# A change to a kernel

A Trainium2 kernel in Tile for eight cores. Each change is traced through the code before it is run; then its result is given, and at the end why.

## The inputs

From the reference program:

~~~python
D_MODEL = 1024
BATCH = 1
SEQ = 512
DEPTH = 1
MIX_WIDTH = D_MODEL
CONV_WIDTH = D_MODEL // 2
CONV_GROUPS = 8
CONV_GROUP_DIM = CONV_WIDTH // CONV_GROUPS
CONV_KSIZE = 31
GMLP_WIDTH = MIX_WIDTH - CONV_WIDTH
GMLP_HEADS = 8
GMLP_HEAD_DIM = GMLP_WIDTH // GMLP_HEADS
CHUNK = 128
N_GROUPS = 4
EXPERTS_PER_GROUP = 8
N_EXPERTS = N_GROUPS * EXPERTS_PER_GROUP
TOP_K_INNER = 2
D_EXPERT = D_MODEL // 4
N_MOD = 6
EPS = 1e-6
kernel_name = "hybrid_conv_gmlp_hmoe_block"
_drawn_inputs = setup_float32
def setup_float32(seed: int = 0) -> dict:
    key = jax.random.key(0)
    ks = jax.random.split(key, 24)
    f32 = jnp.float32
    L, D = DEPTH, D_MODEL
    n = lambda k, shape, s: jax.random.normal(k, shape, f32) * s
    return {
        "x": n(ks[0], (BATCH, SEQ, D), 1.0),
        "c": n(ks[1], (BATCH, D), 1.0),
        "w_ada": n(ks[2], (L, D, N_MOD * D), 0.5 * D ** -0.5),
        "b_ada": n(ks[3], (L, N_MOD * D), 0.01),
        "g_mix": 1.0 + n(ks[4], (L, D), 0.02),
        "w_in": n(ks[5], (L, D, 2 * MIX_WIDTH), D ** -0.5),
        "conv_w": n(ks[6], (L, CONV_KSIZE, CONV_WIDTH), CONV_KSIZE ** -0.5),
        "conv_b": n(ks[7], (L, CONV_WIDTH), 0.01),
        "conv_ln_g": 1.0 + n(ks[8], (L, CONV_GROUPS, CONV_GROUP_DIM), 0.02),
        "conv_ln_b": n(ks[9], (L, CONV_GROUPS, CONV_GROUP_DIM), 0.01),
        "sgu_ln_g": 1.0 + n(ks[10], (L, GMLP_HEADS, GMLP_HEAD_DIM), 0.02),
        "sgu_ln_b": n(ks[11], (L, GMLP_HEADS, GMLP_HEAD_DIM), 0.01),
        "sgu_w": n(ks[12], (L, GMLP_HEADS, CHUNK, CHUNK), CHUNK ** -0.5),
        "sgu_b": 1.0 + n(ks[13], (L, GMLP_HEADS, CHUNK), 0.1),
        "w_out": n(ks[14], (L, MIX_WIDTH, D), MIX_WIDTH ** -0.5),
        "g_ffn": 1.0 + n(ks[15], (L, D), 0.02),
        "w_coarse": n(ks[16], (L, D, N_GROUPS), D ** -0.5),
        "b_coarse": n(ks[17], (L, N_GROUPS), 0.01),
        "w_fine": n(ks[18], (L, N_GROUPS, D, EXPERTS_PER_GROUP), D ** -0.5),
        "b_fine": n(ks[19], (L, N_GROUPS, EXPERTS_PER_GROUP), 0.01),
        "w_gate": n(ks[20], (L, N_EXPERTS, D, D_EXPERT), D ** -0.5),
        "w_up": n(ks[21], (L, N_EXPERTS, D, D_EXPERT), D ** -0.5),
        "w_down": n(ks[22], (L, N_EXPERTS, D_EXPERT, D), D_EXPERT ** -0.5),
        "g_final": 1.0 + n(ks[23], (D,), 0.02),
    }
def setup_float32(seed=0):
    import zlib
    import numpy as np
    out = dict(_drawn_inputs(seed))
    spreads = {}
    factors = {'b_ada': 4.465,
     'g_mix': 7.957,
     'conv_b': 8.0,
     'conv_ln_g': 8.0,
     'conv_ln_b': 64.0,
     'sgu_ln_g': 8.0,
     'sgu_ln_b': 8.0,
     'sgu_b': 3.194,
     'g_ffn': 5.961,
     'b_coarse': 8.0,
     'b_fine': 8.0,
     'g_final': 8.541}
    for name, (base, spread) in spreads.items():
        noise = np.random.default_rng([zlib.crc32(name.encode()), seed]).standard_normal(out[name].shape)
        drawn = base * np.exp(spread * noise) if base else spread * noise
        out[name] = __import__('jax').numpy.asarray(drawn.astype(out[name].dtype))
    for name, factor in factors.items():
        out[name] = (out[name] * factor).astype(out[name].dtype)
    return out
def setup_inputs():
    return {k: jnp.asarray(v).astype(jnp.bfloat16) for k, v in setup_float32(0).items()}
~~~

## The kernel

This version passes the check below.

~~~python
from concourse import mybir
import concourse.bass as bass
F32 = mybir.dt.float32
BF = mybir.dt.bfloat16
F16 = mybir.dt.float16
ALU = mybir.AluOpType
ACT = mybir.ActivationFunctionType
AX = mybir.AxisListType
GROUPS = [list(range(8))]
ALL8 = ("core_a", "core_b", "hbm")
EPS = 1e-6
W = 96
WIN = (0, 32, 128, 160)
CAP = 32
FULL = 50
WIDE = 1.3359375
def input_shard_spec():
    return {
        "c": (None, ALL8),
        "w_ada": (None, ALL8, None),
        "conv_w": (None, None, ALL8),
        "conv_b": (None, ALL8),
        "conv_ln_g": (None, ALL8, None),
        "conv_ln_b": (None, ALL8, None),
        "sgu_ln_g": (None, ALL8, None),
        "sgu_ln_b": (None, ALL8, None),
        "sgu_w": (None, ALL8, None, None),
        "sgu_b": (None, ALL8, None),
    }
def kernel(tc, ins, outs):
    nc = tc.nc
    with tc.sbuf_pool(name="sb", bufs=1) as P, tc.psum_pool(name="ps", bufs=8) as PP:
        with tc.manual_schedule(engines={mybir.EngineType.PE, mybir.EngineType.Activation, mybir.EngineType.DVE, mybir.EngineType.SP}):
            body(tc, nc, P, PP, ins, outs)
def body(tc, nc, P, PP, ins, outs):
    V, A, T, G, SP = nc.vector, nc.scalar, nc.tensor, nc.gpsimd, nc.sync
    def ps(shape, dt=F32):
        return PP.tile(shape, dt, name="ps", tag="p")
    def exchange(dst, src, stream, **pattern):
        with tc.collective(replica_groups=GROUPS, shared_outs=[dst], sems=1, stream=stream) as cc:
            (r,) = cc.sems
            inc = cc.remote_dma_broadcast_einops(dst, src, remote_sem=r, **pattern)
            cc.wait_inc(r, inc, acquire=[dst])
    def after(later, first):
        tc.add_manual_dep(later.ins, first.ins.name, mybir.DependencyInfo(mybir.DependencyClass.Sync, mybir.DependencyReason.DATA), reason="order")
    c_sb = P.tile([128, 1], BF, name="c_sb")
    SP.dma_start(out=c_sb[:], in_=ins["c"][0].unsqueeze(1))
    ada = P.tile([128, 6144], BF, name="ada", tag="t4")
    SP.dma_start(out=ada[:, 0:2048], in_=ins["w_ada"][0, :, 0:2048])
    stA = P.tile([128, 128], BF, name="stA")
    A.dma_start(out=stA[0:48, :], in_=ins["b_ada"][0].rearrange("(a b) -> a b", b=128))
    A.dma_start(out=stA[48:56, :], in_=ins["g_mix"][0].rearrange("(a b) -> a b", b=128))
    x_sb = P.tile([128, 4, 1024], BF, name="x_sb", tag="t1")
    xv = ins["x"][0].rearrange("(a p) d -> p a d", p=128)
    for h in range(2):
        SP.dma_start(out=x_sb[:, 2 * h:2 * h + 2, :], in_=xv[:, 2 * h:2 * h + 2, :])
    identf = P.tile([128, 128], F32, name="identf")
    V.memset(identf[:], 1.0)
    G.affine_select(out=identf[:], in_=identf[:], pattern=[[1, 128]], compare_op=ALU.is_equal, fill=0.0, base=0, channel_multiplier=-1)
    stB = P.tile([128, 128], BF, name="stB")
    V.memset(stB[:], 0.0)
    G.dma_start(out=stB[0:31, 0:64], in_=ins["conv_w"][0])
    sw = P.tile([128, 128], BF, name="sw")
    G.dma_start(out=sw[:], in_=ins["sgu_w"][0, 0])
    betab = P.tile([128, 64], BF, name="betab")
    G.dma_start(out=betab[:], in_=ins["sgu_ln_b"][0, 0].partition_broadcast(128))
    sb_row = P.tile([1, 128], BF, name="sb_row")
    G.dma_start(out=sb_row[:], in_=ins["sgu_b"][0])
    cb_row = P.tile([1, 64], BF, name="cb_row")
    G.dma_start(out=cb_row[:], in_=ins["conv_b"][0:1, :])
    G.dma_start(out=stB[31:32, 0:64], in_=ins["conv_ln_g"][0])
    G.dma_start(out=stB[32:33, 0:64], in_=ins["conv_ln_b"][0])
    G.dma_start(out=stB[31:32, 64:128], in_=ins["sgu_ln_g"][0])
    stC = P.tile([8, 128], BF, name="stC")
    brow = P.tile([1, 36], BF, name="brow")
    gfr = P.tile([64, 1024], BF, name="gfr")
    sg = P.tile([128, 1], F32, name="sg")
    A.activation(sg[:], c_sb[:], ACT.Sigmoid)
    A.dma_start(out=stC[:], in_=ins["g_ffn"][0].rearrange("(a b) -> a b", b=128))
    A.dma_start(out=brow[:, 0:4], in_=ins["b_coarse"][0:1, :])
    A.dma_start(out=brow[:, 4:36], in_=ins["b_fine"][0:1].rearrange("o g e -> o (g e)"))
    ones = P.tile([128, 128], BF, name="ones")
    V.memset(ones[:], 1.0)
    wz = P.tile([128, 512], BF, name="wz")
    V.memset(wz[:], 0.0)
    def warm(n):
        p = ps([128, 512])
        for i in range(n):
            T.matmul(p[:], lhsT=wz[:, 0:128], rhs=wz[:], start=True, stop=True)
    warm(8)
    mhalf = P.tile([128, 4], F32, name="mhalf")
    V.memset(mhalf[:], -0.5)
    ident = P.tile([128, 128], BF, name="ident")
    V.tensor_copy(out=ident[:], in_=identf[:])
    ca = P.tile([128, 1], F32, name="ca")
    V.tensor_tensor(out=ca[:], in0=sg[:], in1=c_sb[:], op=ALU.mult)
    chl = P.tile([128, 2], BF, name="chl")
    V.tensor_copy(out=chl[:, 0:1], in_=ca[:])
    V.tensor_tensor(out=chl[:, 1:2], in0=ca[:], in1=chl[:, 0:1], op=ALU.subtract)
    stp = ps([128, 56], BF)
    T.transpose(stp[:], stA[0:56, :], ident[0:56, 0:56])
    cols1 = P.tile([128, 56], F32, name="cols1")
    V.tensor_copy(out=cols1[:], in_=stp[:])
    ident16 = P.tile([128, 128], F16, name="ident16")
    V.tensor_copy(out=ident16[:], in_=identf[:])
    ident2 = P.tile([128, 64], F32, name="ident2")
    V.tensor_tensor(out=ident2[:], in0=identf[:, 0:64], in1=identf[:, 64:128], op=ALU.add)
    def partial_mm(lo, n, name):
        p = ps([128, n, 2])
        for m in range(n):
            T.matmul(p[:, m, :], lhsT=ada[:, (lo + m) * 128:(lo + m + 1) * 128], rhs=chl[:], start=True, stop=True)
        return p
    def partial_send(p, n, name, stream):
        mine = P.tile([128, n], F32, name=name + "_mine")
        red = V.tensor_reduce(out=mine[:], in_=p[:], axis=AX.X, op=ALU.add)
        every = P.tile([128, 8, n], F32, name=name + "_every")
        exchange(every[:], mine[:], stream, repeat="R p m -> S p R m")
        return every, red
    def partial_sum(every, lo, n, name):
        mod = P.tile([128, n], F32, name=name)
        V.tensor_reduce(out=mod[:], in_=every[:].rearrange("p r m -> p m r"), axis=AX.X, op=ALU.add)
        V.tensor_tensor(out=mod[:], in0=mod[:], in1=cols1[:, lo:lo + n], op=ALU.add)
        return mod
    pmod1 = partial_mm(0, 16, "mod1")
    every1, red1 = partial_send(pmod1, 16, "mod1", "s0")
    pid = SP.partition_id()
    vpid = V.partition_id()
    wi = P.tile([128, 8, 4, 64], BF, name="wi", tag="u0")
    wiv = ins["w_in"][0].rearrange("(k p) (s c) -> p k s c", p=128, s=4)
    for slot, s in ((0, 0), (1, 1), (2, 3), (3, 2)):
        d = SP.dma_start(out=wi[:, :, slot, :], in_=wiv[:, :, s, bass.ds(pid * 64, 64)])
        if slot == 1:
            after(d, red1)
    SP.dma_start(out=ada[:, 2048:6144], in_=ins["w_ada"][0, :, 2048:6144])
    wrb = P.tile([128, 8, 36], BF, name="wrb")
    wo = P.tile([128, 8, 1024], BF, name="wo", tag="wo")
    wg = P.tile([128, 4, 8, 256], BF, name="wg")
    wu = P.tile([128, 4, 8, 256], BF, name="wu")
    wd = P.tile([128, 4, 2, 1024], BF, name="wd")
    SP.dma_start(out=wrb[:, :, 0:4], in_=ins["w_coarse"][0].rearrange("(k p) g -> p k g", p=128))
    for g in range(4):
        SP.dma_start(out=wrb[:, :, 4 + 8 * g:12 + 8 * g], in_=ins["w_fine"][0, g].rearrange("(k p) e -> p k e", p=128))
    wo_d, ex_d = [], []
    SP.dma_start(out=gfr[:], in_=ins["g_final"][:].partition_broadcast(64))
    for h in range(2):
        wo_d.append(SP.dma_start(out=wo[64 * h:64 * h + 64], in_=ins["w_out"][0, 512 * h:512 * h + 512].rearrange("(r p) n -> p r n", p=64)))
    for e in range(4):
        ex_d.append(SP.dma_start(out=wg[:, e], in_=ins["w_gate"][0, bass.ds(pid + 8 * e, 1)].rearrange("e (k p) f -> p (e k) f", p=128)))
        ex_d.append(SP.dma_start(out=wu[:, e], in_=ins["w_up"][0, bass.ds(pid + 8 * e, 1)].rearrange("e (k p) f -> p (e k) f", p=128)))
        ex_d.append(SP.dma_start(out=wd[:, e], in_=ins["w_down"][0, bass.ds(pid + 8 * e, 1)].rearrange("e (k p) f -> p (e k) f", p=128)))
    xT = P.tile([128, 8, 512], BF, name="xT", tag="t2")
    ssx = P.tile([128, 4], F32, name="ssx")
    junk = P.tile([128, 2, 1024], BF, name="junk", tag="u1")
    def xsq(a, eng):
        if eng is A:
            A.activation(junk[:, 0, :], x_sb[:, a, :], ACT.Square, accum_out=ssx[:, a:a + 1])
        else:
            eng.scalar_tensor_tensor(out=junk[:, 1, :], in0=x_sb[:, a, :], scalar=1.0, in1=x_sb[:, a, :], op0=ALU.mult, op1=ALU.mult, accum_out=ssx[:, a:a + 1])
    vx = P.tile([128, 4], F32, name="vx")
    rsx = P.tile([128, 4], F32, name="rsx")
    rsb = P.tile([128, 512], F32, name="rsb")
    def xT_half(h):
        for kk in range(2):
            p = ps([128, 4, 256], BF)
            for j in range(4):
                for a in range(2):
                    T.transpose(p[:, j, a * 128:(a + 1) * 128], x_sb[:, 2 * h + a, (4 * kk + j) * 128:(4 * kk + j + 1) * 128], ident[:])
            if kk:
                A.copy(xT[:, 4 * kk:4 * kk + 4, h * 256:(h + 1) * 256], p[:])
            else:
                V.tensor_copy(out=xT[:, 4 * kk:4 * kk + 4, h * 256:(h + 1) * 256], in_=p[:])
    def x_rs(h):
        c = slice(2 * h, 2 * h + 2)
        V.tensor_scalar(vx[:, c], ssx[:, c], 1.0 / 1024, EPS, op0=ALU.mult, op1=ALU.add)
        G.tensor_tensor(out=rsx[:, c], in0=vx[:, c], in1=mhalf[:, 0:2], op=ALU.pow)
    def x_rsb(h):
        prb = ps([128, 256])
        for a in range(2):
            T.matmul(prb[:, a * 128:(a + 1) * 128], lhsT=rsx[:, 2 * h + a:2 * h + a + 1].to_broadcast([128, 128]), rhs=identf[:], start=True, stop=True)
        A.copy(rsb[:, 256 * h:256 * h + 256], prb[:])
    xsq(0, A)
    warm(2)
    xT_half(0)
    warm(4)
    xsq(1, V)
    xsq(2, A)
    xT_half(1)
    warm(4)
    x_rs(0)
    mod1 = partial_sum(every1, 0, 16, "mod1")
    s1 = P.tile([128, 8], F32, name="s1")
    V.scalar_tensor_tensor(out=s1[:], in0=mod1[:, 8:16], scalar=1.0, in1=cols1[:, 48:56], op0=ALU.add, op1=ALU.mult)
    sh1 = P.tile([128, 8, 2], BF, name="sh1")
    V.tensor_copy(out=sh1[:, :, 0], in_=mod1[:, 0:8])
    V.tensor_tensor(out=sh1[:, :, 1], in0=mod1[:, 0:8], in1=sh1[:, :, 0], op=ALU.subtract)
    whl = P.tile([128, 8, 2, 256], BF, name="whl", tag="t3")
    wiF = wi[:].rearrange("p k s c -> p k (s c)")
    cz = P.tile([128, 2], F32, name="cz")
    def w_hi(eng, t, k):
        cs = slice(t * 128, (t + 1) * 128)
        if eng is A:
            A.activation(whl[:, k, 0, cs], wiF[:, k, cs], ACT.Copy, scale=s1[:, k:k + 1])
        else:
            V.tensor_scalar(whl[:, k, 0, cs], wiF[:, k, cs], s1[:, k:k + 1], None, op0=ALU.mult)
    def w_lo(eng, t, k):
        cs = slice(t * 128, (t + 1) * 128)
        eng.scalar_tensor_tensor(out=whl[:, k, 1, cs], in0=wiF[:, k, cs], scalar=s1[:, k:k + 1], in1=whl[:, k, 0, cs], op0=ALU.mult, op1=ALU.subtract)
    def w_lo_pool(t):
        cs = slice(t * 128, (t + 1) * 128)
        tmp = P.tile([128, 3, 128], F32, name=f"wtmp{t}")
        G.tensor_tensor(out=tmp[:], in0=wiF[:, 5:8, cs], in1=s1[:, 5:8].unsqueeze(2).to_broadcast([128, 3, 128]), op=ALU.mult)
        G.tensor_tensor(out=whl[:, 5:8, 1, cs], in0=tmp[:], in1=whl[:, 5:8, 0, cs], op=ALU.subtract)
    w_hi(V, 0, 5)
    w_hi(V, 0, 0)
    for k in range(5):
        if k < 4:
            w_hi(V, 0, k + 1)
        w_lo(V, 0, k)
    w_hi(A, 0, 6)
    w_hi(A, 0, 7)
    w_lo_pool(0)
    def zc(t):
        pc = ps([128, 2])
        for k in range(8):
            T.matmul(pc[:], lhsT=wiF[:, k, t * 128:(t + 1) * 128], rhs=sh1[:, k, :], start=(k == 0), stop=(k == 7))
        return pc
    def zmm(t, h):
        p = ps([128, 256])
        for k in range(8):
            for hl in range(2):
                T.matmul(p[:], lhsT=whl[:, k, hl, t * 128:(t + 1) * 128], rhs=xT[:, k, 256 * h:256 * h + 256], start=(k == 0 and hl == 0), stop=(k == 7 and hl == 1))
        return p
    yc = P.tile([128, 544], F16, name="yc")
    V.memset(yc[:, 0:30], 0.0)
    sgm = P.tile([64, 512], F32, name="sgm")
    gvu = P.tile([128, 512], F32, name="gvu")
    z1 = P.tile([128, 512], F32, name="z1")
    z2 = P.tile([128, 512], F32, name="z2")
    def z1_ev(h, p):
        s = slice(256 * h, 256 * h + 256)
        V.tensor_tensor(out=z1[:, s], in0=p[:], in1=rsb[:, s], op=ALU.mult)
        A.activation(sgm[:, s], z1[64:128, s], ACT.Sigmoid, bias=cz[64:128, 0:1])
    def yc_ev(h):
        s = slice(256 * h, 256 * h + 256)
        V.scalar_tensor_tensor(out=yc[0:64, 30 + 256 * h:286 + 256 * h], in0=z1[0:64, s], scalar=cz[0:64, 0:1], in1=sgm[:, s], op0=ALU.add, op1=ALU.mult)
        V.tensor_copy(out=yc[64:128, 29 + 256 * h:285 + 256 * h], in_=yc[0:64, 30 + 256 * h:286 + 256 * h])
    def z2_ev(h, p):
        s = slice(256 * h, 256 * h + 256)
        V.tensor_tensor(out=z2[:, s], in0=p[:], in1=rsb[:, s], op=ALU.mult)
        A.activation(gvu[:, s], z2[:, s], ACT.Gelu_apprx_tanh, bias=cz[:, 1:2])
    pc = zc(0)
    x_rsb(0)
    xsq(3, A)
    p1a = zmm(0, 0)
    V.tensor_reduce(out=cz[:, 0:1], in_=pc[:], axis=AX.X, op=ALU.add)
    x_rs(1)
    for k in range(8):
        w_hi(A, 1, k)
    swm = P.tile([128, 128], BF, name="swm")
    G.affine_select(out=swm[:], in_=sw[:], pattern=[[-1, 128]], compare_op=ALU.is_ge, fill=0.0, base=0, channel_multiplier=1)
    V.tensor_copy(out=stB[0:31, 64:128], in_=stB[0:31, 0:64])
    stq = ps([128, 56], BF)
    T.transpose(stq[:, 0:40], stB[0:40, :], ident[0:40, 0:40])
    T.transpose(stq[:, 40:48], stC[:], ident[0:8, 0:8])
    pw = ps([128, 128], BF)
    T.transpose(pw[:], swm[:], ident[:])
    cols2 = P.tile([128, 48], F32, name="cols2")
    V.tensor_copy(out=cols2[:], in_=stq[:, 0:48])
    wt = P.tile([128, 16], F32, name="wt")
    V.memset(wt[:], 0.0)
    V.tensor_copy(out=wt[0:64, :], in_=cols2[0:64, 0:31:2])
    V.tensor_copy(out=wt[64:128, 0:15], in_=cols2[64:128, 1:31:2])
    dg = P.tile([128, 16, 64], BF, name="dg")
    G.tensor_tensor(out=dg[:], in0=ident2[:].unsqueeze(1).to_broadcast([128, 16, 64]), in1=wt[:].unsqueeze(2).to_broadcast([128, 16, 64]), op=ALU.mult)
    swT = P.tile([128, 128], BF, name="swT")
    V.tensor_copy(out=swT[:], in_=pw[:])
    z1_ev(0, p1a)
    p1b = zmm(0, 1)
    for k in range(5):
        w_lo(V, 1, k)
    w_lo_pool(1)
    yc_ev(0)
    x_rsb(1)
    z1_ev(1, p1b)
    yc_ev(1)
    pb2 = ps([128, 128])
    T.matmul(pb2[64:128, :], lhsT=betab[:], rhs=swT[:], start=True, stop=False)
    T.matmul(pb2[64:128, :], lhsT=ones[0:1, 0:64], rhs=sb_row[:], start=False, stop=True)
    b2 = P.tile([128, 128], F32, name="b2")
    V.tensor_copy(out=b2[64:128], in_=pb2[64:128])
    def group_norm(p, out, nm, act=False):
        st = P.tile([128, 2, 6], F32, name="bnst" + nm)
        mv = P.tile([128, 2, 2], F32, name="bnmv" + nm)
        for a in range(2):
            V.bn_stats(out=st[:, a, :], in_=p[:, a, :])
        for a in range(2):
            V.bn_aggr(out=mv[:, a, :], in_=st[:, a, :])
        ve = P.tile([128, 2], F32, name="bnve" + nm)
        V.tensor_scalar(ve[:], mv[:, :, 1], EPS, None, op0=ALU.add)
        rs = P.tile([128, 2], F32, name="bnrs" + nm)
        G.tensor_tensor(out=rs[:], in0=ve[:], in1=mhalf[:, 0:2], op=ALU.pow)
        if act:
            nb = P.tile([128, 2], F32, name="bnnb" + nm)
        def apply():
            if act:
                V.scalar_tensor_tensor(out=nb[:], in0=mv[:, :, 0], scalar=-1.0, in1=rs[:], op0=ALU.mult, op1=ALU.mult)
            for a in range(2):
                if act:
                    A.activation(out[:, a, :], p[:, a, :], ACT.Identity, bias=nb[:, a:a + 1], scale=rs[:, a:a + 1])
                else:
                    V.tensor_scalar(out[:, a, :], p[:, a, :], mv[:, a, 0:1], rs[:, a:a + 1], op0=ALU.subtract, op1=ALU.mult)
        return apply
    yT = P.tile([128, 512], F32, name="yT")
    ysend = P.tile([128, 8, 2, 64], BF, name="ysend")
    vh = P.tile([128, 4, 64], F16, name="vh")
    mx = P.tile([128, 4, 128], F32, name="mx")
    ch = P.tile([128, 4, 64], F32, name="ch")
    def v_norm(h):
        pv = ps([128, 2, 64])
        for a in range(2):
            T.transpose(pv[:, a, :], gvu[0:64, (2 * h + a) * 128:(2 * h + a + 1) * 128], identf[0:64, 0:64])
        return group_norm(pv, vh[:, 2 * h:2 * h + 2, :], f"v{h}")
    def conv(h):
        pcv = ps([128, 2, 64])
        for a_ in range(2):
            a = 2 * h + a_
            T.matmul(pcv[:, a_, :], lhsT=ones[0:1, :], rhs=cb_row[:], start=True, stop=False)
            for i in range(16):
                T.matmul(pcv[:, a_, :], lhsT=yc[:, a * 128 + 2 * i:a * 128 + 2 * i + 128] if i < 15 else yc[0:64, a * 128 + 30:a * 128 + 158],
                         rhs=dg[:, i, :] if i < 15 else dg[0:64, 15, :], start=False, stop=(i == 15))
        return pcv
    def sgu(h):
        s = slice(256 * h, 256 * h + 256)
        pm = ps([128, 2, 128])
        for a in range(2):
            T.matmul(pm[64:128, a, :], lhsT=vh[:, 2 * h + a, :], rhs=swT[:], start=True, stop=True)
        V.scalar_tensor_tensor(out=mx[64:128, 2 * h:2 * h + 2], in0=pm[64:128], scalar=cols2[64:128, 31:32],
                               in1=b2[64:128].unsqueeze(1).to_broadcast([64, 2, 128]), op0=ALU.mult, op1=ALU.add)
        V.tensor_tensor(out=yT[64:128, s], in0=mx[64:128, 2 * h:2 * h + 2].rearrange("p a t -> p (a t)"), in1=gvu[64:128, s], op=ALU.mult)
        yTv = yT[64:128, s].rearrange("p (s q) -> p s q", s=4)
        hi, lo = ysend[64:128, 4 * h:4 * h + 4, 0, :], ysend[64:128, 4 * h:4 * h + 4, 1, :]
        A.copy(hi, yTv)
        return lambda: V.tensor_tensor(out=lo, in0=yTv, in1=hi, op=ALU.subtract)
    def conv_out(h):
        s = slice(256 * h, 256 * h + 256)
        pct = ps([128, 256])
        for a in range(2):
            T.transpose(pct[0:64, a * 128:(a + 1) * 128], ch[:, 2 * h + a, :], identf[:])
        yTv = yT[0:64, s].rearrange("p (s q) -> p s q", s=4)
        hi, lo = ysend[0:64, 4 * h:4 * h + 4, 0, :], ysend[0:64, 4 * h:4 * h + 4, 1, :]
        A.activation(hi, pct[0:64].rearrange("p (s q) -> p s q", s=4), ACT.Silu, bias=cols2[0:64, 32:33], scale=cols2[0:64, 31:32])
        A.activation(yT[0:64, s], pct[0:64], ACT.Silu, bias=cols2[0:64, 32:33], scale=cols2[0:64, 31:32])
        return lambda: V.tensor_tensor(out=lo, in0=yTv, in1=hi, op=ALU.subtract)
    pc0 = conv(0)
    pc = zc(1)
    p2a = zmm(1, 0)
    V.tensor_reduce(out=cz[:, 1:2], in_=pc[:], axis=AX.X, op=ALU.add)
    ap_c0 = group_norm(pc0, ch[:, 0:2, :], "c0", True)
    pmod2 = partial_mm(16, 32, "mod2")
    z2_ev(0, p2a)
    ap_c0()
    p2b = zmm(1, 1)
    every2, red2 = partial_send(pmod2, 32, "mod2", "s6")
    after(wo_d[1], red2)
    ap_v0 = v_norm(0)
    z2_ev(1, p2b)
    pre = P.tile([128, 1], F32, name="pre")
    A.activation(pre[:], mhalf[:, 0:1], ACT.Silu)
    pc1 = conv(1)
    ap_v0()
    ap_v1 = v_norm(1)
    lo_c0 = conv_out(0)
    ap_c1 = group_norm(pc1, ch[:, 2:4, :], "c1", True)
    ap_v1()
    warm(4)
    ap_c1()
    lo_s0 = sgu(0)
    lo_s1 = sgu(1)
    lo_c1 = conv_out(1)
    lo_c0()
    lo_s0()
    lo_s1()
    mod2 = partial_sum(every2, 16, 32, "mod2")
    s2 = P.tile([128, 8], F32, name="s2")
    V.scalar_tensor_tensor(out=s2[:], in0=mod2[:, 16:24], scalar=1.0, in1=cols2[:, 40:48], op0=ALU.add, op1=ALU.mult)
    sh2 = mod2[:, 8:16]
    g12 = P.tile([128, 8], F32, name="g12")
    V.tensor_tensor(out=g12[:], in0=mod2[:, 0:8], in1=s2[:], op=ALU.mult)
    wr = P.tile([128, 8, 36], F32, name="wr")
    V.tensor_copy(out=wr[:], in_=wrb[:])
    onesf = P.tile([1, 64], F32, name="onesf")
    V.memset(onesf[:], 1.0)
    browf = P.tile([1, 36], F32, name="browf")
    V.tensor_copy(out=browf[:], in_=brow[:])
    lo_c1()
    prc = ps([64, 36])
    for k in range(8):
        T.matmul(prc[:], lhsT=mod2[:, 8 + k:9 + k].to_broadcast([128, 64]), rhs=wr[:, k, :], start=(k == 0), stop=False)
    T.matmul(prc[:], lhsT=onesf[:], rhs=browf[:], start=False, stop=True)
    yr = P.tile([128, 8, 2, 64], BF, name="yr")
    exchange(yr[:], ysend[:], "s1", rearrange="R p S h q -> S p R h q")
    xTo = P.tile([128, 8, 64], F32, name="xTo")
    V.tensor_copy(out=xTo[:], in_=xT[:, :, bass.ds(vpid * 64, 64)])
    xs2 = P.tile([128, 8, 64], F32, name="xs2")
    V.tensor_tensor(out=xs2[:], in0=xTo[:], in1=s2[:].unsqueeze(2).to_broadcast([128, 8, 64]), op=ALU.mult)
    warm(4)
    rc = P.tile([64, 36], F32, name="rc")
    V.tensor_copy(out=rc[:], in_=prc[:])
    tri = P.tile([128, 128], BF, name="tri")
    G.memset(tri[:], 1.0)
    G.affine_select(out=tri[:], in_=tri[:], pattern=[[1, 128]], compare_op=ALU.is_ge, fill=0.0, base=0, channel_multiplier=-1)
    iota16 = P.tile([128, 256], F16, name="iota16")
    G.iota(iota16[:], pattern=[[1, 256]], base=1, channel_multiplier=0, allow_small_or_imprecise_dtypes=True)
    iotap = P.tile([128, 2], F32, name="iotap")
    G.iota(iotap[:], pattern=[[128, 2]], base=1, channel_multiplier=1, allow_small_or_imprecise_dtypes=True)
    gcst = P.tile([128, 4, 4], F32, name="gcst")
    sgn = P.tile([128, 4, 4], F32, name="sgn")
    rks = P.tile([128, 4, 5], F32, name="rks")
    V.memset(rks[:], -float(CAP))
    rnd = P.tile([128, 1], F32, name="rnd")
    V.memset(rnd[:], -float(CAP))
    steps = P.tile([128, 7], F32, name="steps")
    for k in range(7):
        V.memset(steps[:, k:k + 1], WIDE * CAP * (k + 1) + 0.5)
    for g, b in enumerate((0.0, 129.0, 128.0, 257.0)):
        V.memset(gcst[:, :, g:g + 1], b)
        V.memset(sgn[:, :, g:g + 1], -1.0 if g % 2 else 1.0)
    hd = P.tile([128, 4, 2, 128], BF, name="hd")
    V.memset(hd[:], 0.0)
    selq = P.tile([128, 16], F32, name="selq")
    V.tensor_reduce(out=selq[:], in_=identf[:].rearrange("p (r q) -> p q r", q=16), axis=AX.X, op=ALU.add)
    sel = P.tile([128, 4, 64], BF, name="sel")
    V.memset(sel[:], 0.0)
    for i in range(4):
        V.tensor_copy(out=sel[:, i, i:64:4], in_=selq[:])
    x1 = P.tile([128, 8, 64], F32, name="x1")
    at = P.tile([128, 8, 64], F32, name="at")
    ab = P.tile([128, 8, 64], BF, name="ab")
    al = P.tile([128, 4, 64], BF, name="al")
    sq = P.tile([128, 8, 64], BF, name="sq")
    hh = P.tile([128, 2, 4, 512], BF, name="hh")
    pss = ps([64, 1])
    pl = ps([64, 36])
    def wout(h):
        for j in range(4):
            if h and j == 2:
                post(0)()
            m = 4 * h + j
            pm = ps([128, 64])[:]
            for r in range(8):
                for hl in range(2):
                    mm = T.matmul(pm, lhsT=wo[:, r, m * 128:(m + 1) * 128], rhs=yr[:, r, hl, :], start=(r == 0 and hl == 0), stop=(r == 7 and hl == 1))
                    if m == 0 and r == 0 and hl == 0:
                        first = mm
            V.scalar_tensor_tensor(out=x1[:, m, :], in0=pm, scalar=mod2[:, m:m + 1], in1=xTo[:, m, :], op0=ALU.mult, op1=ALU.add)
            V.scalar_tensor_tensor(out=at[:, m, :], in0=pm, scalar=g12[:, m:m + 1], in1=xs2[:, m, :], op0=ALU.mult, op1=ALU.add)
            if m == 3:
                A.activation(sq[:, 0:4], x1[:, 0:4], ACT.Square)
                A.copy(ab[:, 0:4], at[:, 0:4])
                G.tensor_tensor(out=al[:], in0=at[:, 0:4], in1=ab[:, 0:4], op=ALU.subtract)
            if m == 6:
                A.activation(sq[:, 4:7], x1[:, 4:7], ACT.Square)
            if m == 7:
                A.activation(sq[:, 7], x1[:, 7], ACT.Square)
                A.copy(ab[:, 4:8], at[:, 4:8])
        return first if h == 0 else None
    def plmm(k):
        T.matmul(pl[:], lhsT=at[:, k, :], rhs=wr[:, k, :], start=False, stop=(k == 7))
    def post(h):
        ha = P.tile([64, 512], BF, name=f"ha{h}")
        if h:
            for k in range(4):
                T.matmul(pl[:], lhsT=ab[:, k, :], rhs=wrb[:, k, :], start=(k == 0), stop=False)
                T.matmul(pl[:], lhsT=al[:, k, :], rhs=wrb[:, k, :], start=False, stop=False)
            plmm(4)
            plmm(5)
            for k in range(8):
                T.matmul(pss[:], lhsT=sq[:, k, :], rhs=ones[:, 0:1], start=(k == 0), stop=(k == 7))
            plmm(6)
            plmm(7)
        p = ps([64, 512], BF)
        for j in range(4):
            T.transpose(p[:, j * 128:(j + 1) * 128], ab[:, 4 * h + j, :], ident[:])
        A.copy(ha[:], p[:])
        return lambda: exchange(hh[:, h], ha[:], f"h{h}", repeat="R (q i) d -> S (R q) i d", sizes=dict(i=4))
    first_wo = wout(0)
    wout(1)
    send_h1 = post(1)
    def small(n, name):
        return P.tile([64, n], F32, name=name)
    ve2 = small(1, "ve2")
    ve2_i = V.tensor_scalar(ve2[:], pss[:], 1.0 / 1024, EPS, op0=ALU.mult, op1=ALU.add)
    gt = P.tile([64, 8, 5], F32, name="gt")
    rs2 = small(1, "rs2")
    G.tensor_tensor(out=rs2[:], in0=ve2[:], in1=mhalf[0:64, 0:1], op=ALU.pow)
    V.tensor_copy(out=gt[:, :, 4], in_=rs2[:].to_broadcast([64, 8]))
    L = P.tile([64, 36], F32, name="L")
    V.scalar_tensor_tensor(out=L[:], in0=pl[:], scalar=rs2[:], in1=rc[:], op0=ALU.mult, op1=ALU.add)
    cm = small(1, "cm")
    V.tensor_reduce(out=cm[:], in_=L[:, 0:4], axis=AX.X, op=ALU.max)
    oh = small(4, "oh")
    oh_i = V.tensor_scalar(oh[:], L[:, 0:4], cm[:], None, op0=ALU.is_equal)
    fm = P.tile([64, 8, 4], F32, name="fm")
    V.tensor_tensor(out=fm[:], in0=L[:, 4:36].rearrange("p (g e) -> p e g", g=4), in1=oh[:].unsqueeze(1).to_broadcast([64, 8, 4]), op=ALU.mult)
    fs = small(8, "fs")
    V.tensor_reduce(out=fs[:], in_=fm[:], axis=AX.X, op=ALU.add)
    top = small(8, "top")
    V.max(out=top[:], in_=fs[:])
    msk = small(8, "msk")
    V.tensor_scalar(msk[:], fs[:], top[:, 1:2], None, op0=ALU.is_ge)
    gt_i = V.tensor_tensor(out=gt[:, :, 0:4], in0=msk[:].unsqueeze(2).to_broadcast([64, 8, 4]), in1=oh[:].unsqueeze(1).to_broadcast([64, 8, 4]), op=ALU.mult)
    gr = P.tile([128, 4, 5], F32, name="gr")
    exchange(gr[:], gt[:], "s3", rearrange="R (q i) S g -> S (R q) i g", sizes=dict(i=4))
    send_h1()
    irs = small(1, "irs")
    V.tensor_tensor(out=irs[:], in0=ve2[:], in1=rs2[:], op=ALU.mult)
    cd = small(4, "cd")
    V.tensor_scalar(cd[:], L[:, 0:4], cm[:], None, op0=ALU.subtract)
    ct = small(4, "ct")
    A.activation(ct[:], cd[:], ACT.Tanh, scale=0.5)
    d21 = small(1, "d21")
    V.tensor_tensor(out=d21[:], in0=top[:, 1:2], in1=top[:, 0:1], op=ALU.subtract)
    t21 = small(1, "t21")
    A.activation(t21[:], d21[:], ACT.Tanh, scale=0.5)
    num = small(4, "num")
    V.tensor_scalar(num[:], ct[:], 1.0, None, op0=ALU.add)
    den = small(4, "den")
    V.tensor_scalar(den[:], ct[:], -1.0, 1.0, op0=ALU.mult, op1=ALU.add)
    V.reciprocal(den[:], den[:])
    sm = small(1, "sm")
    V.scalar_tensor_tensor(out=num[:], in0=num[:], scalar=1.0, in1=den[:], op0=ALU.mult, op1=ALU.mult, accum_out=sm[:])
    for d in ex_d[4:6]:
        after(d, first_wo)
    for d in ex_d[6:8]:
        after(d, gt_i)
    pg = small(1, "pg")
    ph = small(1, "ph")
    w12 = small(2, "w12")
    ia = small(8, "ia")
    ib = small(8, "ib")
    gt2 = P.tile([64, 8, 4], F32, name="gt2")
    mks = P.tile([128, 4, 4], BF, name="mks")
    mk_i = V.tensor_tensor(out=mks[:], in0=gr[:, :, 0:4], in1=sgn[:], op=ALU.mult)
    V.tensor_scalar(ph[:], t21[:], 0.5, 0.5, op0=ALU.mult, op1=ALU.add)
    V.reciprocal(pg[:], sm[:])
    V.tensor_scalar(pg[:], pg[:], irs[:], None, op0=ALU.mult)
    cnt6 = P.tile([128, 4, 6], BF, name="cnt6")
    G.tensor_tensor(out=cnt6[:, :, 0:2], in0=gr[:, :, 0:4:2], in1=gr[:, :, 1:4:2], op=ALU.add)
    G.tensor_scalar(cnt6[:, :, 2:6], gr[:, :, 0:4], WIDE, None, op0=ALU.mult)
    g2row = P.tile([128, 1024], F32, name="g2row", tag="g2")
    for h in range(2):
        p = ps([128, 512])
        for j in range(4):
            T.matmul(p[:, j * 128:(j + 1) * 128], lhsT=mod2[:, 24 + 4 * h + j:25 + 4 * h + j].to_broadcast([128, 128]), rhs=identf[:], start=True, stop=True)
        A.copy(g2row[:, h * 512:(h + 1) * 512], p[:])
    x1h = P.tile([64, 1024], BF, name="x1h")
    x1l = P.tile([64, 1024], BF, name="x1l")
    x1f = P.tile([64, 1024], F32, name="x1f", tag="xg")
    for h in range(2):
        p = ps([64, 512])
        for j in range(4):
            T.transpose(p[:, j * 128:(j + 1) * 128], x1[:, 4 * h + j, :], identf[:])
        A.copy(x1h[:, h * 512:(h + 1) * 512], p[:])
        A.copy(x1f[:, h * 512:(h + 1) * 512], p[:])
    warm(1)
    pc2 = ps([128, 22])
    pr = pc2[:, 0:16].rearrange("p (i g) -> p i g", i=4)
    pcn = pc2[:, 16:22]
    T.matmul(pr, lhsT=tri[:], rhs=mks[:], start=True, stop=False)
    for i in range(3):
        T.matmul(pr[:, i + 1:4, :], lhsT=ones[:], rhs=mks[:, i:i + 1, :].to_broadcast([128, 3 - i, 4]), start=False, stop=(i == 2))
    for i in range(4):
        T.matmul(pcn, lhsT=ones[:], rhs=cnt6[:, i, :], start=(i == 0), stop=(i == 3))
    rg = P.tile([128, 4, 4], F32, name="rg")
    V.tensor_tensor(out=rg[:], in0=pr, in1=gcst[:], op=ALU.add)
    V.tensor_tensor(out=rks[:, :, 0:4], in0=pr, in1=mks[:], op=ALU.mult)
    mxc = P.tile([128, 1], F32, name="mxc")
    V.tensor_reduce(out=mxc[:], in_=pcn, axis=AX.X, op=ALU.max)
    V.tensor_tensor(out=rg[:], in0=rg[:], in1=gr[:, :, 0:4], op=ALU.mult)
    rk = P.tile([128, 4], F32, name="rk")
    V.tensor_reduce(out=rk[:], in_=rks[:], axis=AX.X, op=ALU.add)
    V.tensor_tensor(out=w12[:, 1:2], in0=pg[:], in1=ph[:], op=ALU.mult)
    lim = P.tile([128, 1], F32, name="lim")
    V.tensor_scalar(lim[:], mxc[:], FULL + 0.5, 1024.0, op0=ALU.is_le, op1=ALU.mult)
    pos = P.tile([128, 4], F32, name="pos")
    V.tensor_reduce(out=pos[:], in_=rg[:], axis=AX.X, op=ALU.add)
    V.tensor_tensor(out=w12[:, 0:1], in0=pg[:], in1=w12[:, 1:2], op=ALU.subtract)
    rsl = P.tile([128, 4], F32, name="rsl")
    V.scalar_tensor_tensor(out=rsl[:], in0=rk[:], scalar=lim[:], in1=gr[:, :, 4], op0=ALU.is_le, op1=ALU.mult)
    S = P.tile([128, 4, 256], F16, name="S")
    V.tensor_scalar(ia[:], fs[:], top[:, 1:2], w12[:, 0:1], op0=ALU.is_gt, op1=ALU.mult)
    V.tensor_scalar(ib[:], fs[:], top[:, 1:2], w12[:, 1:2], op0=ALU.is_equal, op1=ALU.mult)
    for i in range(4):
        V.tensor_scalar(S[:, i, :], iota16[:], pos[:, i:i + 1], rsl[:, i:i + 1], op0=ALU.is_equal, op1=ALU.mult)
        if i == 0:
            V.tensor_tensor(out=ia[:], in0=ia[:], in1=ib[:], op=ALU.add)
        if i == 1:
            gt2_i = V.tensor_tensor(out=gt2[:], in0=ia[:].unsqueeze(2).to_broadcast([64, 8, 4]), in1=oh[:].unsqueeze(1).to_broadcast([64, 8, 4]), op=ALU.mult)
    for d in ex_d[8:]:
        after(d, gt2_i)
    pos16 = P.tile([128, 4], F16, name="pos16")
    V.scalar_tensor_tensor(out=pos16[:], in0=rk[:], scalar=lim[:], in1=pos[:], op0=ALU.is_le, op1=ALU.mult)
    gg = P.tile([128, 4, 4], F32, name="gg")
    exchange(gg[:], gt2[:], "s4", rearrange="R (q i) S g -> S (R q) i g", sizes=dict(i=4))
    after(G.tensor_tensor(out=x1l[:], in0=x1f[:], in1=x1h[:], op=ALU.subtract), gt2_i)
    X = P.tile([128, 8, 256], BF, name="X", tag="t1")
    def dispatch(between=None):
        for mg in range(2):
            pp = [ps([128, 256]) for _ in range(4)]
            for i, j in [(a, b) for a in range(4) for b in range(4)] if mg == 0 else [(a, b) for b in range(4) for a in range(4)]:
                T.matmul(pp[j][:], lhsT=hh[:, mg, i, j * 128:(j + 1) * 128], rhs=S[:, i, :], start=(i == 0), stop=(i == 3))
            for j in range(4):
                m = 4 * mg + j
                if j % 2:
                    A.activation(X[:, m, :], pp[j][:], ACT.Identity, bias=sh2[:, m:m + 1])
                else:
                    V.tensor_scalar(X[:, m, :], pp[j][:], sh2[:, m:m + 1], None, op0=ALU.add)
            if mg == 0 and between:
                between()
    more = P.tile([128, 1], F32, name="more")
    more_i = P.tile([128, 1], mybir.dt.int32, name="more_i")
    bigc = P.tile([128, 1], F32, name="bigc")
    over = P.tile([128, 7], F32, name="over")
    gr16 = P.tile([128, 4, 4], F16, name="gr16")
    def between():
        V.tensor_reduce(out=bigc[:], in_=pcn[:, 2:6], axis=AX.X, op=ALU.max)
        V.tensor_scalar(over[:], steps[:], bigc[:], None, op0=ALU.is_lt)
        V.tensor_reduce(out=more[:], in_=over[:], axis=AX.X, op=ALU.add)
        V.scalar_tensor_tensor(out=more[:], in0=lim[:], scalar=1.0, in1=more[:], op0=ALU.is_lt, op1=ALU.mult)
        V.tensor_copy(out=gr16[:], in_=gg[:])
    dispatch(between)
    mores = P.tile([128, 8, 1], F32, name="mores")
    exchange(mores[:], more[:], "s5", repeat="R p m -> S p R m")
    yeh = [P.tile([128, 2, 512], BF, name=f"ye{h}", tag=t) for h, t in ((0, "t2"), (1, "ye1"))]
    spare = P.tile([128, 8, 1024], BF, name="spare", tag="wo")
    def gate_up(e):
        p = ps([128, 4, W])
        for t in range(4):
            w = wg if t < 2 else wu
            for k in range(8):
                T.matmul(p[:, t, :], lhsT=w[:, e, k, (t % 2) * 128:(t % 2 + 1) * 128], rhs=X[:, k, WIN[e]:WIN[e] + W], start=(k == 0), stop=(k == 7))
        return p
    sls = [P.tile([128, 2, W], F32, name=f"sl{e}") for e in range(4)]
    ugs = [P.tile([128, 2, W], F32, name=f"ug{e}") for e in range(4)]
    def hidden(e, p):
        sl, ug = sls[e], ugs[e]
        A.activation(sl[:], p[:, 0:2, :], ACT.Silu)
        V.tensor_tensor(out=ug[:], in0=p[:, 2:4, :], in1=grow[:, e:e + 1, :].to_broadcast([128, 2, W]), op=ALU.mult)
        o = WIN[e] % 128
        V.tensor_tensor(out=hd[:, e, :, o:o + W], in0=ug[:], in1=sl[:], op=ALU.mult)
    def down(ye):
        for h, cc in ((0, 0), (0, 1), (1, 0), (1, 1)):
            p = ps([128, 512])
            for j in range(4):
                e, f = 2 * cc + j // 2, j % 2
                T.matmul(p[:], lhsT=hd[:, e, f, :], rhs=wd[:, e, f, h * 512:(h + 1) * 512], start=(j == 0), stop=(j == 3))
            V.tensor_tensor(out=ye[h][:, cc, :], in0=p[:], in1=g2row[:, h * 512:(h + 1) * 512], op=ALU.mult)
    grow = P.tile([128, 4, W], F32, name="grow")
    ST = P.tile([128, 2, 512], BF, name="ST")
    def experts(ST, ye):
        pgr = ps([128, 4, W])
        for e in range(4):
            for i in range(4):
                T.matmul(pgr[:, e, :], lhsT=gr16[:, i, e:e + 1].to_broadcast([128, 128]), rhs=S[:, i, WIN[e]:WIN[e] + W], start=(i == 0), stop=(i == 3))
        A.copy(grow[:], pgr[:])
        pe = gate_up(0)
        ppb = ps([128, 512])
        for i in range(4):
            T.matmul(ppb[:, i * 128:(i + 1) * 128], lhsT=pos16[:, i:i + 1].to_broadcast([128, 128]), rhs=ident16[:], start=True, stop=True)
        for cc in range(2):
            V.tensor_scalar(ST[:, cc, :], ppb[:], iotap[:, cc:cc + 1], None, op0=ALU.is_equal)
        hidden(0, pe)
        for e in range(1, 4):
            hidden(e, gate_up(e))
        down(ye)
    experts(ST[:], yeh)
    V.tensor_reduce(out=more_i[:], in_=mores[:].rearrange("p r m -> p (r m)"), axis=AX.X, op=ALU.max)
    yo = P.tile([128, 2, 4, 512], BF, name="yo", tag="t3")
    yss = [P.tile([128, 4, 512], BF, name=f"ys{h}", tag=f"u{h}") for h in range(2)]
    def combine(h, ys, ST, ye, add):
        pp = [ps([128, 512]) for _ in range(4)]
        if add:
            for i in range(4):
                T.matmul(pp[i][:], lhsT=ident[:], rhs=ys[:, i, :], start=True, stop=False)
        for cc in range(2):
            for i in range(4):
                T.matmul(pp[i][:], lhsT=ST[:, cc, i * 128:(i + 1) * 128], rhs=ye[h][:, cc, :], start=(cc == 0 and not add), stop=(cc == 1))
        for i in range(4):
            p = pp[i]
            if i % 2 == h:
                A.copy(ys[:, i, :], p[:])
            else:
                V.tensor_copy(out=ys[:, i, :], in_=p[:])
    for h in range(2):
        combine(h, yss[h][:], ST[:], yeh, False)
        exchange(yo[:, h], yss[h][:], f"y{h}", rearrange="R (S q) i d -> S (R q) i d", sizes=dict(q=16))
    def owner_sum(h, yo):
        p = ps([64, 512])
        T.matmul(p[:], lhsT=ident[0:64, 0:64], rhs=x1h[:, h * 512:(h + 1) * 512], start=True, stop=False)
        T.matmul(p[:], lhsT=ident[0:64, 0:64], rhs=x1l[:, h * 512:(h + 1) * 512], start=False, stop=False)
        for i in range(4):
            T.matmul(p[:], lhsT=sel[:, i, :], rhs=yo[:, h, i, :], start=False, stop=(i == 3))
        return p
    rounds = nc.values_load(more_i[0:1, 0:1], min_val=0, max_val=7, skip_runtime_bounds_check_because="a sum of seven comparisons is within 0 and 7")
    ysx = spare[:, 0:4, :].rearrange("p (h a) (b d) -> p h (a b) d", h=2, b=2)
    yox = spare[:, 4:8, :].rearrange("p (h a) (b d) -> p h (a b) d", h=2, b=2)
    with tc.If(rounds):
        V.memset(spare[:, 0:4, :], 0.0)
        with tc.For_i(0, rounds) as _:
            sg4 = P.tile([128, 4], F32, name="sg4")
            b4 = P.tile([128, 4], F32, name="b4")
            V.tensor_reduce(out=sg4[:], in_=mks[:], axis=AX.X, op=ALU.add)
            V.tensor_tensor(out=rg[:], in0=gr[:, :, 0:4], in1=gcst[:], op=ALU.mult)
            V.tensor_reduce(out=b4[:], in_=rg[:], axis=AX.X, op=ALU.add)
            V.tensor_scalar(rnd[:], rnd[:], float(CAP), None, op0=ALU.add)
            t4 = P.tile([128, 4], F32, name="t4")
            V.tensor_scalar(t4[:], rk[:], rnd[:], None, op0=ALU.subtract)
            v4 = P.tile([128, 4], F32, name="v4")
            V.tensor_scalar(v4[:], t4[:], 1.0, None, op0=ALU.is_ge)
            V.scalar_tensor_tensor(out=v4[:], in0=t4[:], scalar=float(CAP), in1=v4[:], op0=ALU.is_le, op1=ALU.mult)
            V.scalar_tensor_tensor(out=v4[:], in0=lim[:].to_broadcast([128, 4]), scalar=1.0, in1=v4[:], op0=ALU.is_lt, op1=ALU.mult)
            V.tensor_tensor(out=pos[:], in0=t4[:], in1=sg4[:], op=ALU.mult)
            V.tensor_tensor(out=pos[:], in0=pos[:], in1=b4[:], op=ALU.add)
            V.tensor_tensor(out=pos[:], in0=pos[:], in1=v4[:], op=ALU.mult)
            for i in range(4):
                V.tensor_scalar(S[:, i, :], iota16[:], pos[:, i:i + 1], gr[:, i, 4:5], op0=ALU.is_equal, op1=ALU.mult)
            V.tensor_copy(out=pos16[:], in_=pos[:])
            dispatch()
            experts(ST[:], yeh)
            combine(0, ysx[:, 0], ST[:], yeh, True)
            combine(1, ysx[:, 1], ST[:], yeh, True)
        exchange(spare[:, 4:8, :].rearrange("p a d -> p (a d)"), spare[:, 0:4, :].rearrange("p a d -> p (a d)"), "yx", rearrange="R (S q) f -> S (R q) f", sizes=dict(q=16))
        for h in range(2):
            hs = slice(h * 512, (h + 1) * 512)
            p = owner_sum(h, yox)
            V.tensor_copy(out=x1f[:, hs], in_=p[:])
            V.tensor_copy(out=x1h[:, hs], in_=x1f[:, hs])
            V.tensor_tensor(out=x1l[:, hs], in0=x1f[:, hs], in1=x1h[:, hs], op=ALU.subtract)
    og = P.tile([128, 2, 4, 512], BF, name="og", tag="t4")
    ov = outs[0][0].rearrange("(p i) d -> p i d", i=4)
    xg = P.tile([64, 1024], F32, name="xg", tag="xg")
    fo = P.tile([64, 1024], BF, name="fo")
    ss = P.tile([64, 2], F32, name="ss")
    jk = P.tile([64, 512], BF, name="jk")
    for h in range(2):
        hs = slice(h * 512, (h + 1) * 512)
        p = owner_sum(h, yo)
        A.activation(jk[:], p[:], ACT.Square, accum_out=ss[:, h:h + 1])
        if h == 0:
            V.tensor_tensor(out=xg[:, hs], in0=p[:], in1=gfr[:, hs], op=ALU.mult)
    s3 = small(1, "s3")
    V.tensor_tensor(out=s3[:], in0=ss[:, 0:1], in1=ss[:, 1:2], op=ALU.add)
    V.tensor_scalar(s3[:], s3[:], 1.0 / 1024, EPS, op0=ALU.mult, op1=ALU.add)
    rs3 = small(1, "rs3")
    G.tensor_tensor(out=rs3[:], in0=s3[:], in1=mhalf[0:64, 0:1], op=ALU.pow)
    V.tensor_tensor(out=xg[:, 512:1024], in0=p[:], in1=gfr[:, 512:1024], op=ALU.mult)
    V.tensor_scalar(fo[:, 0:512], xg[:, 0:512], rs3[:], None, op0=ALU.mult)
    A.activation(fo[:, 512:1024], xg[:, 512:1024], ACT.Copy, scale=rs3[:])
    for h in range(2):
        exchange(og[:, h], fo[:, h * 512:(h + 1) * 512], f"o{h}", repeat="R (q i) d -> S (R q) i d", sizes=dict(i=4))
        SP.dma_start(out=ov[:, :, h * 512:(h + 1) * 512], in_=og[:, h])
~~~

## The check

Each version is built for the chip and then run in the instruction-level simulator with its race detector on. The run must end, and the outputs must be finite and agree with the reference within bounds. A version can fail by a data race, a semaphore race, a deadlock, NaN or inf, wrong values, a read of memory that it has not written, or a refusal by the build. The simulator fills memory that was never written with NaN and refuses most reads of bytes that still belong to an earlier tile. Tile gives a tile its slot at its first write; tiles of one tag take their slots in the order in which the code first writes them, while other ready work may be reordered; a deadlock over slots is found when the kernel is built.

## Change 1, to the kernel above

~~~diff
--- before.py
+++ after.py
@@ -694,13 +694,36 @@
     for h in range(2):
         combine(h, yss[h][:], ST[:], yeh, False)
         exchange(yo[:, h], yss[h][:], f"y{h}", rearrange="R (S q) i d -> S (R q) i d", sizes=dict(q=16))
-    def owner_sum(h, yo):
-        p = ps([64, 512])
-        T.matmul(p[:], lhsT=ident[0:64, 0:64], rhs=x1h[:, h * 512:(h + 1) * 512], start=True, stop=False)
-        T.matmul(p[:], lhsT=ident[0:64, 0:64], rhs=x1l[:, h * 512:(h + 1) * 512], start=False, stop=False)
-        for i in range(4):
-            T.matmul(p[:], lhsT=sel[:, i, :], rhs=yo[:, h, i, :], start=False, stop=(i == 3))
-        return p
+    og = P.tile([128, 2, 4, 512], BF, name="og", tag="t4")
+    ov = outs[0][0].rearrange("(p i) d -> p i d", i=4)
+    xg = P.tile([64, 1024], F32, name="xg", tag="xg")
+    fo = P.tile([64, 1024], BF, name="fo")
+    ss = P.tile([64, 2], F32, name="ss")
+    jk = P.tile([64, 512], BF, name="jk")
+    s3 = small(1, "s3")
+    rs3 = small(1, "rs3")
+    def finish(parts, stream):
+        for h in range(2):
+            hs = slice(h * 512, (h + 1) * 512)
+            p = ps([64, 512])
+            T.matmul(p[:], lhsT=ident[0:64, 0:64], rhs=x1h[:, hs], start=True, stop=False)
+            T.matmul(p[:], lhsT=ident[0:64, 0:64], rhs=x1l[:, hs], start=False, stop=False)
+            for y in parts:
+                for i in range(4):
+                    T.matmul(p[:], lhsT=sel[:, i, :], rhs=y[:, h, i, :], start=False, stop=(i == 3 and y is parts[-1]))
+            A.activation(jk[:], p[:], ACT.Square, accum_out=ss[:, h:h + 1])
+            if h == 0:
+                V.tensor_tensor(out=xg[:, hs], in0=p[:], in1=gfr[:, hs], op=ALU.mult)
+        V.tensor_tensor(out=s3[:], in0=ss[:, 0:1], in1=ss[:, 1:2], op=ALU.add)
+        V.tensor_scalar(s3[:], s3[:], 1.0 / 1024, EPS, op0=ALU.mult, op1=ALU.add)
+        G.tensor_tensor(out=rs3[:], in0=s3[:], in1=mhalf[0:64, 0:1], op=ALU.pow)
+        V.tensor_tensor(out=xg[:, 512:1024], in0=p[:], in1=gfr[:, 512:1024], op=ALU.mult)
+        V.tensor_scalar(fo[:, 0:512], xg[:, 0:512], rs3[:], None, op0=ALU.mult)
+        A.activation(fo[:, 512:1024], xg[:, 512:1024], ACT.Copy, scale=rs3[:])
+        for h in range(2):
+            exchange(og[:, h], fo[:, h * 512:(h + 1) * 512], f"{stream}{h}", repeat="R (q i) d -> S (R q) i d", sizes=dict(i=4))
+            SP.dma_start(out=ov[:, :, h * 512:(h + 1) * 512], in_=og[:, h])
+    finish([yo], "o")
     rounds = nc.values_load(more_i[0:1, 0:1], min_val=0, max_val=7, skip_runtime_bounds_check_because="a sum of seven comparisons is within 0 and 7")
     ysx = spare[:, 0:4, :].rearrange("p (h a) (b d) -> p h (a b) d", h=2, b=2)
     yox = spare[:, 4:8, :].rearrange("p (h a) (b d) -> p h (a b) d", h=2, b=2)
@@ -730,32 +753,4 @@
             combine(0, ysx[:, 0], ST[:], yeh, True)
             combine(1, ysx[:, 1], ST[:], yeh, True)
         exchange(spare[:, 4:8, :].rearrange("p a d -> p (a d)"), spare[:, 0:4, :].rearrange("p a d -> p (a d)"), "yx", rearrange="R (S q) f -> S (R q) f", sizes=dict(q=16))
-        for h in range(2):
-            hs = slice(h * 512, (h + 1) * 512)
-            p = owner_sum(h, yox)
-            V.tensor_copy(out=x1f[:, hs], in_=p[:])
-            V.tensor_copy(out=x1h[:, hs], in_=x1f[:, hs])
-            V.tensor_tensor(out=x1l[:, hs], in0=x1f[:, hs], in1=x1h[:, hs], op=ALU.subtract)
-    og = P.tile([128, 2, 4, 512], BF, name="og", tag="t4")
-    ov = outs[0][0].rearrange("(p i) d -> p i d", i=4)
-    xg = P.tile([64, 1024], F32, name="xg", tag="xg")
-    fo = P.tile([64, 1024], BF, name="fo")
-    ss = P.tile([64, 2], F32, name="ss")
-    jk = P.tile([64, 512], BF, name="jk")
-    for h in range(2):
-        hs = slice(h * 512, (h + 1) * 512)
-        p = owner_sum(h, yo)
-        A.activation(jk[:], p[:], ACT.Square, accum_out=ss[:, h:h + 1])
-        if h == 0:
-            V.tensor_tensor(out=xg[:, hs], in0=p[:], in1=gfr[:, hs], op=ALU.mult)
-    s3 = small(1, "s3")
-    V.tensor_tensor(out=s3[:], in0=ss[:, 0:1], in1=ss[:, 1:2], op=ALU.add)
-    V.tensor_scalar(s3[:], s3[:], 1.0 / 1024, EPS, op0=ALU.mult, op1=ALU.add)
-    rs3 = small(1, "rs3")
-    G.tensor_tensor(out=rs3[:], in0=s3[:], in1=mhalf[0:64, 0:1], op=ALU.pow)
-    V.tensor_tensor(out=xg[:, 512:1024], in0=p[:], in1=gfr[:, 512:1024], op=ALU.mult)
-    V.tensor_scalar(fo[:, 0:512], xg[:, 0:512], rs3[:], None, op0=ALU.mult)
-    A.activation(fo[:, 512:1024], xg[:, 512:1024], ACT.Copy, scale=rs3[:])
-    for h in range(2):
-        exchange(og[:, h], fo[:, h * 512:(h + 1) * 512], f"o{h}", repeat="R (q i) d -> S (R q) i d", sizes=dict(i=4))
-        SP.dma_start(out=ov[:, :, h * 512:(h + 1) * 512], in_=og[:, h])
+        finish([yo, yox], "x")
~~~

### Trace

1. The diff, in order.
 - Hunk 1 removes `owner_sum` and moves `og` (tag "t4"), `xg` (tag "xg"), `fo`, `ss`, `jk`, `s3`, `rs3` ahead of the `values_load`. It adds `finish(parts, stream)`: 6 or 10 matmuls per half into a [64,512] F32 PSUM tile of tag "p", the norm, two exchanges on streams `o0`,`o1` or `x0`,`x1`, and two output DMAs. It calls `finish([yo], "o")` before `tc.If(rounds)`.
 - Hunk 2 removes the update of `x1f`, `x1h`, `x1l` inside the If and the old tail, and puts `finish([yo, yox], "x")` as the last line. Its indentation decides where it runs: the removed `for h in range(2):` stood at eight spaces, inside `with tc.If(rounds):`, and the new line also has eight.

2. Which value reaches the output? With `rounds` = 0 only the first `finish` runs: x1h + x1l + the sum over `sel` of `yo`, the old sum with the same accumulation flags. With `rounds` > 0 the second `finish` recomputes from x1h, x1l, yo and yox and stores over the same `ov`. Formerly x1 + yox was rounded to an h/l pair; now both are summed in F32 PSUM. The algebra agrees.

3. Accumulation by hand. `parts=[yo]`: start at x1h, then x1l, then i = 0..3, with stop at i = 3 since `y is parts[-1]`. `parts=[yo, yox]`: x1h, x1l, yo i = 0..3 with stop False, yox i = 0..3 with stop at the tenth. `yo` is a tile and `yox` an AP; identity works on each. `y[:, h, i, :]` on `yo` [128,2,4,512] gives [128,512].

4. Shape of `yox`: `spare[:, 4:8, :]` is [128,4,1024]; "p (h a) (b d) -> p h (a b) d" with h=2, b=2 gives [128,2,4,512]. `yox[:, h, i, :]` is [128,512], as in the removed `owner_sum(h, yox)`. The operand is legal for the PE.

5. Can `xg` take its slot while `x1f` (same tag, bufs=1) is still in use? `x1f` is read by the Pool subtraction into `x1l`, and formerly also inside the If; that later access is removed. The only remaining accesses to `x1f` precede `finish`. Had the old in-If write remained, a moved `xg` would have had to wait for it; the hunk deletes it. The first write of `xg` waits for the Pool read that produces `x1l`, which the same `finish` also needs. No cycle.

6. `og`, tag "t4": the earlier tenant is `ada`, last read by `partial_mm(16, 32, "mod2")`, far earlier. `og` is first written by the `o0` exchange through `shared_outs=[dst]`. Remote cores write a local `og`; the collective must see that the slot is free on every core. That was the case before at the same tenancy, and now happens earlier only by the If block, which does not touch `ada`.

7. Second use of `og`: is `og[:, h]` overwritten by stream `x0` on a remote core while the first output DMA still reads it on this core? A fast core may enter the If and send `fo` to a slow core. `exchange` opens `tc.collective(... shared_outs=[dst] ...)`; the language describes collectives as having ready signals that peers wait for ("a collective's ready signals are exempt, since its peers wait for them"). So a receiver's readiness for `dst` is signalled, and `shared_outs` names `og[:, h]`, whose prior accessor is the SP DMA. The second exchange thus follows the local DMA's read by Tile's WAR tracking plus that signal. There is also an intervening all-core exchange: `yx` inside the If requires data from each core, though it does not itself order the peer's `o` output DMA. The closing line is `shared_outs=[dst]`.

8. Is the branch uniform across cores? `rounds` derives from `mores`, the maximum over all eight cores after `exchange(mores[:], more[:], "s5", ...)`, so every core takes the same branch. The two new exchanges in the If have the same participation as the `yx` exchange already there. A collective inside an If therefore has the same number of callers on each core.

9. Two DMAs to the same `ov`: `ov[:, :, h*512:(h+1)*512]` is written by `o` then by `x`. The Trainium skill's page on DMA says that two DMAs on one queue are not ordered, only a completion semaphore orders them. Here both are Tile DMAs, and Tile tracks WAW on the DRAM access, so the later one waits. In addition, the second reads `og[:, h]` after exchange `x`, which follows the first DMA's read as in step 7. A DRAM WAW thus rests on the access history for `outs[0]`.

10. `fo`, `ss`, `jk`, `s3`, `rs3` are rewritten in the second call. `fo` was read by the `o` exchanges as a source; its rewrite at `V.tensor_scalar(fo[:, 0:512]...)` must follow send completion. `remote_dma_broadcast_einops(dst, src, ...)` reads `src`; Tile records it as an access, as with `ysx` rewritten across For_i trips and `fo`'s other producers. `ss` is F32 [64,2], each column rewritten by `accum_out`. The passing kernel writes `ssx` with `accum_out` into memory never initialised, so `accum_out` overwrites rather than adds; the second round is not doubled. `ss[:, h:h+1]` is written on A and read on V, tracked.

11. PSUM: `p` outlives the h loop; after it, `p` is the h=1 tile, read by `V.tensor_tensor(out=xg[:, 512:1024], in0=p[:], ...)`. Bufs is 8 and the tag holds few live tiles. In the If, the `combine` tiles are in the loop and released before `finish`. For h=1 A reads `p` for Square and V reads `p`; Tile orders same-bank pairs of two engines.

12. Does the early `finish` disturb the If's inputs? The If reads `mks`, `gr`, `rk`, `lim`, `hh`, `sh2`, `wg`, `wd`, `ysx` and others; `finish` writes `og`, `xg`, `fo`, `ss`, `jk`, `s3`, `rs3`, `ov` and PSUM only. Tag "t3" (`yo`) and "wo" (`spare`) keep their tenants. `spare` is allocated before and first written in the If by `V.memset(spare[:, 0:4, :], 0.0)`; no new first write shifts its order.

13. SBUF growth: no new tile exists, so the space sum does not change. `og` stays [128,2,4,512] BF = 8192 B against `ada` 12288 B in "t4"; `xg` equals `x1f` at 4096 B.

14. `values_load` now sits after `finish([yo], "o")` in code, so each engine loads the register after its share of the tail. `more_i` is written before and unchanged by `finish`. The load's engines under manual schedule merely come later, and no exchange waits on the load.

15. Remaining semaphores: `sems=1` per collective, with distinct streams `o0`,`o1`,`x0`,`x1`; `x0` and `x1` appear once, inside an If but outside the For_i. Each `wait_inc(r, inc, ...)` is on its own collective's semaphore. In the untaken branch neither increments nor waits occur on any core, by step 8.

16. Weighing. The riskiest new access is the second remote write of `og[:, h]` while the first output DMA may be reading; `shared_outs=[dst]` closes it, with the uniform `rounds` holding the participation equal. Next is the double write of `ov`, held by dependency tracking of the output. What remains is residual doubt about collectives within the If and extra streams. The forecast is a pass.

Verdict before the run: it passes the check (chance of passing: 77 in 100).

### Result

The version deadlocked.

~~~text
concourse.bass_interp.DeadlockException: Deadlock detected!
Tile t4_1488 (needed by I-1470, BassTileLoopBlock from kernel.py::732) is waiting for a slot of tag 't4' (without tag= or offset=, a tile's tag is its name) of pool 'sb' (bufs=1); all of that tag's slots are held by og_1419.
If the tiles on a line above must be live at the same time, raise bufs= for their tag or give some of them another tag.
Core 0, ins I-1786, InstRemoteDMABroadcastHostgenTriggerAnt from kernel.py::42 deadlocked waiting for instruction I-1782, InstTensorCopy from kernel.py::691 to complete in instruction I-1786
Core 0, ins I-1786, InstRemoteDMABroadcastHostgenTriggerAnt from kernel.py::42 deadlocked waiting for instruction I-1779, InstTensorCopy from kernel.py::693 to complete in instruction I-1786
Core 0, ins I-1786, InstRemoteDMABroadcastHostgenTriggerAnt from kernel.py::42 deadlocked waiting for instruction I-1760, InstTensorCopy from kernel.py::693 to complete in instruction I-1786
Core 0, ins I-1786, InstRemoteDMABroadcastHostgenTriggerAnt from kernel.py::42 deadlocked waiting for instruction I-1761, InstTensorCopy from kernel.py::691 to complete in instruction I-1786
Core 0, ins I-1787, InstRemoteWaitInc from kernel.py::43 deadlocked waiting for instruction I-1786, InstRemoteDMABroadcast
~~~

## Trying a fix

The first line of the message names a tile t4_1488 that wants the one slot of tag 't4', held by og_1419. The loop block at kernel.py::732 is `with tc.For_i(0, rounds) as _:`, counted from the hunk header. In its body stands `t4 = P.tile([128, 4], F32, name="t4")`. It has no tag=, so its tag is its name, the tag of `ada` and `og`. Before the change the tenants came as `ada`, `t4`, `og`. `finish([yo], "o")` now writes `og` first, and `finish([yo, yox], "x")` uses it after the loop, so the loop and `og`'s release wait for each other. The copies at 691 and 693 are likely the loop's own, held with it; the message is cut. The scratch tile needs its own tag; `og` must stay live. No other untagged tile is named like a foreign tag.

~~~diff
--- before.py
+++ after.py
@@ -737,5 +737,5 @@
             V.tensor_reduce(out=b4[:], in_=rg[:], axis=AX.X, op=ALU.add)
             V.tensor_scalar(rnd[:], rnd[:], float(CAP), None, op0=ALU.add)
-            t4 = P.tile([128, 4], F32, name="t4")
+            t4 = P.tile([128, 4], F32, name="trel", tag="trel")
             V.tensor_scalar(t4[:], rk[:], rnd[:], None, op0=ALU.subtract)
             v4 = P.tile([128, 4], F32, name="v4")
~~~

With tag "trel" the loop's scratch tile no longer asks for the slot of `og`, so the For_i block can be scheduled while `og` lives on to the second `finish`. The new tag adds 16 bytes per partition, 32 if padded, against a sum that appears to leave room. What the deadlock may have hidden is the second push into `og`, the second store to `ov`, or the x0 and x1 collectives inside the If. Readiness signals and tracked accesses should order these, so a pass is likelier. Chance of passing: 77 in 100.

The patched version passed the check.

The run confirms that the tag clash was the whole fault that the check saw. It does not test the second push into `og` or the second store to `ov` apart from the rest. Nothing printed gives the value of `rounds` for the inputs of the check; where it is 0, neither of them runs. The patched version was not run on a chip. The patch cures the fault for the check: no line shared data through the old tag. It adds one small slot and keeps the whole change.

## Why change 1 failed

With bufs=1, two tiles of one tag cannot both be live; the pool rule that the message prints makes an untagged tile's name its tag. Before the change the order of the code protected these lines: the last use of `ada` came before the loop, and `og` was first written after it, so each tenant was finished before the next one's first write.

On a chip. The build stops while the instructions are being ordered, so no program exists and nothing reaches a chip.

The trace in hindsight. Step 6 went wrong at "the earlier tenant is `ada`". It took only the lines with an explicit `tag="t4"` and never searched for tiles named `t4`. Its remark that the If block "does not touch `ada`" is true but misses the slot. Step 12 compounded this: it listed the If's inputs and the tags "t3" and "wo", but not the tiles that the loop itself allocates.

Step 13's sizes are right (8192, 12288 and 4096 bytes), and no tile was added, but it counted space without lifetimes.

Step 10's ground for `ss` holds: memory never written is NaN in the simulator, so an `accum_out` that added to it would have spoiled `ssx`. Its example for `fo` does not hold: `ysx` is rewritten inside the loop, but its only send comes after the loop, so it shows no rewrite of a buffer already sent. The patched version keeps the reuse of both tiles. Step 7 leaned on a ready signal for `shared_outs`; the patched version keeps that reuse of `og`, and its pass agrees with the step, but proves it only if the inputs make `rounds` larger than 0, which is not printed.

Step 14's statement that each engine loads the register after its share of the tail rests on `tc.manual_schedule`, whose list of engines leaves out Pool. Its "no exchange waits on the load" is false: the exchanges `yx`, `x0` and `x1` stand inside `tc.If(rounds)`, whose condition is the loaded value. Step 15's claim that the untaken branch sees no increments is also wrong, though harmless here: where the arms announce different totals, the join pads the smaller one up to the largest.

To carry over. When a change stretches a tile's life across other code, such as a loop or an If, list every tile first written in that code, counting an untagged tile's name as its tag, and check that none needs the slot that the stretched tile holds.
